# A change to a kernel

A Trainium2 kernel in raw Bass. Each change is traced through the code before it is run; then its result is given, and at the end why.

## The inputs

From the reference program:

~~~python
D_MODEL = 1024
BATCH = 1
SEQ = 1024
DEPTH = 2
CHUNK = 64
HEAD_DIM = 64
POOL_WIDTH = D_MODEL // 4
POOL_WINDOWS = (2, 4, 8, 16)
POOL_GROUPS = len(POOL_WINDOWS)
POOL_GROUP_DIM = POOL_WIDTH // POOL_GROUPS
SWA_HEADS = (3 * D_MODEL // 8) // HEAD_DIM
SWA_KV_HEADS = SWA_HEADS // 3
SWA_GROUP = SWA_HEADS // SWA_KV_HEADS
SWA_WINDOW = 128
SWA_BAND_CHUNKS = SWA_WINDOW // CHUNK
SWA_BAND = SWA_BAND_CHUNKS * CHUNK
FOX_HEADS = (D_MODEL - POOL_WIDTH) // HEAD_DIM - SWA_HEADS
FOX_BLOCK = 128
REL_BUCKETS = 32
REL_MAX_DISTANCE = 128
MEM_LEN = 256
XATTN_HEADS = 4
XATTN_HEAD_DIM = D_MODEL // XATTN_HEADS
D_FF = 4 * D_MODEL
RMS_EPS = 1e-6
NEG_INF = -1e30
IN_WIDTHS = (POOL_WIDTH,
             SWA_HEADS * HEAD_DIM, SWA_KV_HEADS * HEAD_DIM, SWA_KV_HEADS * HEAD_DIM,
             FOX_HEADS * HEAD_DIM, FOX_HEADS * HEAD_DIM, FOX_HEADS * HEAD_DIM, FOX_HEADS)
D_IN = sum(IN_WIDTHS)
MIX_WIDTH = POOL_WIDTH + (SWA_HEADS + FOX_HEADS) * HEAD_DIM
def setup_inputs(seed: int = 0) -> dict:
    key = jax.random.key(seed)
    ks = jax.random.split(key, 24)
    f32 = jnp.float32
    def nrm(k, shape, scale):
        return jax.random.normal(k, shape, f32) * scale
    res = (2.0 * DEPTH) ** -0.5
    return {
        'x': nrm(ks[0], (BATCH, SEQ, D_MODEL), 1.0),
        'mem': nrm(ks[1], (BATCH, MEM_LEN, D_MODEL), 1.0),
        'rel_bias': nrm(ks[2], (REL_BUCKETS, SWA_HEADS), 0.5),
        'g_mix': 1.0 + nrm(ks[3], (DEPTH, D_MODEL), 0.05),
        'w_in': nrm(ks[4], (DEPTH, D_MODEL, D_IN), D_MODEL ** -0.5),
        'fgate_bias': 3.0 + nrm(ks[5], (DEPTH, FOX_HEADS), 0.5),
        'pool_w': nrm(ks[6], (DEPTH, POOL_GROUPS, POOL_GROUP_DIM, POOL_GROUP_DIM), POOL_GROUP_DIM ** -0.5),
        'pool_scale': 1.0 + nrm(ks[7], (DEPTH, POOL_WIDTH), 0.1),
        'sinks': nrm(ks[8], (DEPTH, SWA_HEADS), 1.0),
        'w_out': nrm(ks[9], (DEPTH, MIX_WIDTH, D_MODEL), MIX_WIDTH ** -0.5 * res),
        'g_mem': 1.0 + nrm(ks[10], (DEPTH, D_MODEL), 0.05),
        'g_xattn': 1.0 + nrm(ks[11], (DEPTH, D_MODEL), 0.05),
        'wq_x': nrm(ks[12], (DEPTH, D_MODEL, D_MODEL), D_MODEL ** -0.5),
        'wk_x': nrm(ks[13], (DEPTH, D_MODEL, D_MODEL), D_MODEL ** -0.5),
        'wv_x': nrm(ks[14], (DEPTH, D_MODEL, D_MODEL), D_MODEL ** -0.5),
        'wo_x': nrm(ks[15], (DEPTH, D_MODEL, D_MODEL), D_MODEL ** -0.5 * res),
        'g_ff': 1.0 + nrm(ks[16], (DEPTH, D_MODEL), 0.05),
        'w_ff1': nrm(ks[17], (DEPTH, D_MODEL, D_FF), D_MODEL ** -0.5),
        'w_ff2': nrm(ks[18], (DEPTH, D_FF, D_MODEL), D_FF ** -0.5 * res),
        'g_final': 1.0 + nrm(ks[19], (D_MODEL,), 0.05),
    }
def setup_inputs(seed=0):
    import zlib
    import numpy as np
    out = dict(_drawn_inputs(seed))
    spreads = {}
    factors = {'g_mix': 3.225, 'sinks': 64.0, 'g_mem': 8.0, 'g_xattn': 8.0}
    for name, (base, spread) in spreads.items():
        noise = np.random.default_rng([zlib.crc32(name.encode()), seed]).standard_normal(out[name].shape)
        drawn = base * np.exp(spread * noise) if base else spread * noise
        out[name] = __import__('jax').numpy.asarray(drawn.astype(out[name].dtype))
    for name, factor in factors.items():
        out[name] = (out[name] * factor).astype(out[name].dtype)
    return out
~~~

## The kernel

This version passes the check below. Parts that the changes do not touch are left out, as marked.

~~~python
from contextlib import ExitStack
import numpy as np
import concourse.bass as bass
from concourse import mybir
F32 = mybir.dt.float32
F32R = mybir.dt.float32r
BF16 = mybir.dt.bfloat16
ALU = mybir.AluOpType
ACT = mybir.ActivationFunctionType
AX_X = mybir.AxisListType.X
P = 128
LAYERS = 2
D = 1024
KT = D // P
T = 1024
HALF = 512
TT = T // P
MEM = 256
HD = 64
BANK = 512
NEG = -1e30
EPS = 1e-6
SWA_HEADS, KV_HEADS, FOX_HEADS, X_HEADS = 6, 2, 6, 4
# ... lines 24 to 28 left out
OUT_SLAB, XQ_SLAB, XO_SLAB, FF_SLAB = 32, 40, 48, 56
FF_CHUNKS = 4
SLABS = FF_SLAB + FF_CHUNKS * 16
POOL_ROW, SQ_ROW, SK_ROW, SV_ROW, FQ_ROW, FK_ROW, FV_ROW = 0, 256, 640, 768, 896, 1280, 1664
PAIRS = T // 256
SWA_ITERS, FOX_ITERS = 3, 3
SWA_UNITS, FOX_UNITS, X_UNITS = 2 * PAIRS, 2 * PAIRS, PAIRS
SWA_BANKS, FOX_BANKS, X_BANKS = 2 * PAIRS, 2 * sum(range(1, PAIRS + 1)), PAIRS
FOX_U0 = SWA_ITERS * SWA_UNITS
X_U0 = FOX_U0 + FOX_ITERS * FOX_UNITS
UNITS = X_U0 + X_HEADS * X_UNITS
FOX_B0 = SWA_ITERS * SWA_BANKS
X_B0 = FOX_B0 + FOX_ITERS * FOX_BANKS
BANKS = X_B0 + X_HEADS * X_BANKS
# ... lines 43 to 48 stand in the diff
S = 8
def swa_units():
    return [dict(head=hd, jj=jj, banks=1) for hd in range(2) for jj in range(PAIRS)]
def fox_units():
    return [dict(head=hd, jj=jj, banks=jj + 1) for hd in range(2) for jj in range(PAIRS)]
# ... lines 54 to 56 left out
    at, out = 0, []
# ... lines 58 to 61 left out
def build(nc, x, mem, weights, gate_w, gate_b, gains, mem_gain, pool_w, pool_scale, sinks, rel_bias,
# ... lines 63 to 66 left out
    ctx.enter_context(nc.sbuf_tensor("arena", [P, arena_bytes // 4 + 8], F32))
    def at(name, offset, shape, dt=F32):
        return nc.alloc_sbuf_tensor_at(name, shape, dt, offset=base + offset)
    K = 1024
    H0, G0, B0 = 0, 32 * K, 96 * K
    W0 = 160 * K
    h = at("h", H0, [P, KT * T])
    g_hi = at("g_hi", G0, [P, KT * T], F32R)
    g_lo = at("g_lo", G0 + 32 * K, [P, KT * T], F32R)
    q_stage = at("q_stage", G0, [P, T])
    k_stage = at("k_stage", G0 + 4 * K, [P, T])
# ... lines 78 to 83 stand in the diff
    xq_lo = at("xq_lo", G0 + 24 * K, [P, 2, 2, T], F32R)
    xk_hi = at("xk_hi", G0 + 40 * K, [P, 2, 2, MEM], F32R)
    xk_lo = at("xk_lo", G0 + 44 * K, [P, 2, 2, MEM], F32R)
    xv_hi = at("xv_hi", G0 + 48 * K, [P, 2, 2, MEM], F32R)
    xv_lo = at("xv_lo", G0 + 52 * K, [P, 2, 2, MEM], F32R)
# ... lines 89 to 128 left out
    gate_row0 = at("gate_row0", W0 + 36 * K, [P, T])
    gate_row1 = at("gate_row1", W0 + 24 * K, [P, T])
    small = [W0 + 40 * K]
    def tiny(name, shape, dt=F32):
        n = int(np.prod(shape[1:])) * (2 if dt == BF16 else 4)
        t = at(name, small[0], shape, dt)
        small[0] += (n + 31) // 32 * 32
        assert small[0] <= arena_bytes, (name, small[0])
        return t
# ... lines 138 to 140 left out
    ones = tiny("ones", [P, P])
    gain = tiny("gain", [P, 7 * KT])
    mgain = tiny("mgain", [P, LAYERS * KT])
    pool_wt = tiny("pool_wt", [P, 2, P])
# ... lines 145 to 159 stand in the diff
    onehot_sb = at("onehot_sb", G0 + 5 * K, [BUCKETS, REL])
    ps = ctx.enter_context(nc.psum_tensor("ps", [P, 8 * BANK], F32))
    def bank(b, n=BANK, off=0):
        return ps[:, b * BANK + off:b * BANK + off + n]
# ... lines 164 to 168 left out
    z_bias = nc.dram_tensor("z_bias", [P, SWA_HEADS * 256], F32).ap()
    z_memt = nc.dram_tensor("z_memt", [P, KT * MEM], F32).ap()
    def sem(name):
        return ctx.enter_context(nc.semaphore(name))
# ... lines 173 to 176 left out
    taken = sem("taken")
# ... lines 178 to 205 left out
    band_ready = sem("band_ready")
# ... lines 207 to 212 left out
    xq_high, xq_low = sem("xq_high"), [sem("xq_low0"), sem("xq_low1")]
    xk_high, xk_low = sem("xk_high"), sem("xk_low")
    xv_turned, xv_high, xv_low = sem("xv_turned"), sem("xv_high"), sem("xv_low")
# ... lines 216 to 225 stand in the diff
    t_high = sem("t_high")
    t_low = sem("t_low")
    weighted = sem("weighted")
# ... lines 229 to 234 left out
        ("sp", nc.sync), ("pe", nc.tensor), ("act", nc.scalar), ("dve", nc.vector),
# ... lines 236 to 269 left out
        return S if any(s is c for c in up(COUNTING)) else 0
    def need(s, n):
        return n + credit(s)
    SD = S * 16
    def settle(engine):
        engine.sem_inc(settled[engine.engine], 1)
# ... lines 276 to 298 left out
    def _(sp):
# ... lines 300 to 312 left out
        for dst, src in ((gain[:, :], gains), (mgain[:, :], mem_gain), (pscale[:, :], pool_scale),
# ... lines 314 to 316 left out
            sp.dma_start(dst, src).then_inc(const_in, 16)
# ... lines 318 to 325 left out
        sp.dma_start(z_bias, band_bias[:, :, :].rearrange("p h c -> p (h c)")).then_inc(bias_out, 16)
# ... lines 327 to 333 left out
        with sp.Fori(0, LAYERS) as l:
            sp.wait_ge(product, need(product, 2 * l * SLABS))
# ... lines 336 to 349 left out
            for g in range(KV_HEADS):
                load_twice(first_k[g], SK_ROW + HD * g, k_in)
            for hd in range(2):
                load_twice(swa_q[hd], SQ_ROW + HD * 3 * hd, q_in)
# ... lines 354 to 365 stand in the diff
            with sp.Fori(0, FOX_ITERS) as p:
                sp.wait_ge(v_low, l * 4 + 1 + p)
                sp.dma_start(v_stage[:, :], z_in[bass.ds(FV_ROW + P * p, P), :]).then_inc(v_in, 16)
                for hd in range(2):
# ... lines 370 to 373 left out
                    sp.wait_ge(maxed, need(maxed, 2 * (l * UNITS + FOX_U0 + (p * 2 + hd - 1) * PAIRS)))
                    row = (gate_row0, gate_row1)[hd]
# ... lines 376 to 379 left out
            sp.wait_ge(product, need(product, 2 * (l * SLABS + XQ_SLAB)))
            settle(sp)
            with sp.Fori(0, X_HEADS) as xh:
# ... lines 383 to 388 left out
                for dt in range(2):
                    for dst, src in ((xk_stage, z_mem[bass.ds(xh * 256 + dt * P, P), :]),
                                     (xq_stage, z_q[bass.ds(xh * 256 + dt * P, P), :]),
                                     (xv_stage, z_mem[bass.ds(D + xh * 256 + dt * P, P), :])):
                        sp.dma_start(dst[:, dt, :], src).then_inc(x_in, 16)
# ... lines 394 to 401 left out
    def _(pe):
# ... lines 403 to 407 left out
        def slab(n, par, rhs, ready=None, halves=2, width=HALF):
            pe.wait_ge(w_low[par], S + n - par + 2)
            for half in range(halves):
                pe.wait_ge(taken, need(taken, 2 * n + half - 3))
                for kt in range(KT):
# ... lines 413 to 415 left out
                    hi, lo = rhs(kt, half)
# ... lines 417 to 440 left out
        for hd in range(SWA_HEADS):
# ... lines 442 to 464 left out
        def scores_dense(o, qt, khi, klo, width, masked):
            for c in range(0, width, BANK):
                w = min(BANK, width - c)
                mm(o[:, c:c + w], qt, khi[:, c:c + w], start=True, stop=False)
                last = mm(o[:, c:c + w], qt, klo[:, c:c + w], start=False,
                          stop=not (masked is not None and c + w == width))
            if masked is not None:
                last = mm(o[:, width - 256:width], ident_b[:, :], masked, start=False, stop=True)
# ... lines 473 to 483 stand in the diff
            pe.wait_ge(maxed, need(maxed, t - 1))
            scores_dense(bank(2 * a, width), qk[:, 3 * hd, j * P:(j + 1) * P],
                         qk[:, 3 * hd + 1, 0:width], qk[:, 3 * hd + 2, 0:width], width,
                         causal[:, a, :]).then_inc(scores, 1)
        def cross_scores(u, a, t):
# ... lines 489 to 495 left out
            last.then_inc(scores, 1)
        def turn(o, slot, col, source=probs):
            return nc.tensor.transpose(o, source[:, slot, col:col + P], ident[:, :])
# ... lines 499 to 506 stand in the diff
                last = turn(bank(b, P, 3 * P), s0, 0)
            return last
        def dense_turn(u, k, bk, tb, source=probs):
            b, s0 = 4 + bk % 2, 2 * (k % 2)
# ... lines 511 to 514 left out
        def swa_weigh(u, k, bk, tb):
            jj, hd, o = u["jj"], u["head"], 6 + k % 2
# ... lines 517 to 548 left out
        def attention(units, numbers, count, scores_of, turn_of, weigh, before, values_in, hook):
            n, firsts = len(units), first_banks(units)
            def score(u0, i, k, a):
                if a == 0 and k % PAIRS == 0:
                    before(i, k)
                scores_of(units[k % n], a, 2 * u0 + 2 * k + a)
            def turn_bank(u0, b0, k, tb):
                bk = firsts[k % n] + k // n * firsts[n] + tb
                if tb == 0:
                    pe.wait_ge(probs_ready, 2 * (u0 + k) + 2)
                pe.wait_ge(t_low, need(t_low, b0 + bk - 1))
                turn_of(units[k % n], k, bk, tb).then_inc(turned, 1)
            def iteration(i, more):
                u0, b0 = (pe.snap(x) for x in numbers(i))
                limit = n + 2 if more else n
                for k, u in enumerate(units):
                    for tb in range(max(2, u["banks"])):
                        if 1 <= tb + 1 < u["banks"]:
                            turn_bank(u0, b0, k, tb + 1)
                        if tb < 2 and k + 2 < limit:
                            score(u0, i, k + 2, tb)
                        if tb == 0:
                            values_in(i, k)
                            pe.wait_ge(out_taken, need(out_taken, u0 + k - 1))
                        if tb < u["banks"]:
                            pe.wait_ge(t_low, need(t_low, b0 + firsts[k] + tb + 1))
                            weigh(u, k, firsts[k] + tb, tb).then_inc(weighted, 1)
                    hook(i, k, more, b0 + firsts[k + 1])
                    if k + 1 < n or more:
                        turn_bank(u0, b0, k + 1, 0)
            u0, b0 = (pe.snap(x) for x in numbers(0))
            for k in range(2):
                for a in range(2):
                    score(u0, 0, k, a)
            turn_bank(u0, b0, 0, 0)
            with pe.Fori(0, count - 1) as i:
                iteration(i, True)
            iteration(count - 1, False)
# ... lines 587 to 594 left out
        with pe.Fori(0, LAYERS) as l:
# ... lines 596 to 648 left out
            def fox_hook(i, k, more, banks):
# ... lines 650 to 682 left out
            def cross_hook(i, k, more, banks):
# ... lines 684 to 723 left out
    def _(act):
        go = nc.scalar.activation
        def split_high(n, par):
# ... lines 727 to 729 left out
            go(w_hi[:, par, :], w_stage[:, par, :], ACT.Copy).then_inc(w_high, 1)
        def store(n, par, dst, width=T):
            act.wait_ge(taken, need(taken, 2 * n + 2))
            act.dma_start(dst, spill[:, par, 0:width]).then_inc(spilled[par], 16)
        def gain_and_square(q, kt, half, which):
# ... lines 735 to 740 left out
            go(squares[:, half, :], h[:, c], ACT.Square).then_inc(squared, 1)
        def inverse_roots(k):
            for half in range(2):
                act.wait_ge(stats, 2 * k + half + 1)
                go(squares[:, half, :], bank(6 + half), ACT.Ln, scale=1.0 / D).then_inc(log_ms, 1)
# ... lines 746 to 749 left out
        def updated(l, first, norm_base, which):
            with act.Fori(0, 4) as pair:
# ... lines 752 to 754 left out
                for par in range(2):
                    for half in range(2):
                        act.wait_ge(taken, need(taken, 2 * n + 2 * par + half + 1))
                        gain_and_square(q + 2 * par + half, i + par, half, which)
                    split_high(n + 2 + par, par)
        def high_bank(k, bk, b0, width):
# ... lines 761 to 779 stand in the diff
                if kind == "cross":
                    dst = b_hi[:, bass.ds(col + 2 * hd * T, 2 * T)].rearrange("p (d t) -> p d t", d=2)
                    go(dst[:, :, jj * 256:(jj + 1) * 256],
# ... lines 783 to 788 left out
            def high_output(u0, col, k):
                if kind != "cross":
                    rows = slice(64 * units[k]["head"], 64 * units[k]["head"] + 64)
                    act.wait_ge(out_taken, need(out_taken, u0 + k + 1))
# ... lines 793 to 799 stand in the diff
                        if tb < u["banks"]:
                            high_bank(k, firsts[k] + tb, b0, bank_width(kind, u))
# ... lines 802 to 808 stand in the diff
                    if k == n - 1:
# ... lines 810 to 818 stand in the diff
            iteration(count - 1, False)
        act.wait_ge(mtok_in, 16)
        for t in range(2):
            go(spill[:, t, :], mem_tok[:, t, :], ACT.Square, accum_out=mstat[:, t:t + 1])\
                .then_inc(mem_sq, 1)
        act.wait_ge(mem_step, 1)
        go(mstat[:, 4:6], mstat[:, 2:4], ACT.Ln).then_inc(mem_step, 1)
        act.wait_ge(mem_step, 2)
        go(mstat[:, 6:8], mstat[:, 4:6], ACT.Exp, scale=-0.5).then_inc(mem_step, 1)
        for hd in range(SWA_HEADS):
            act.wait_ge(rel_done, hd + 1)
            go(rel_rows[:, hd, :], bank(hd, REL), ACT.Copy, scale=8.0).then_inc(rel_copied, 1)
# ... lines 831 to 842 left out
        with act.Fori(0, LAYERS) as l:
            act.wait_ge(mem_in, 16 * (l + 1))
            for kt in range(KT):
                go(mem_hi[:, kt, :], mem_t[:, kt, :], ACT.Copy,
                   scale=mgain[:, bass.ds(l * KT + kt, 1)]).then_inc(mem_high, 1)
            act.wait_ge(gate_in, 16 * (l + 1))
            act.wait_ge(gate_split, 4 * l + 2)
            go(gate_wt[:, :, 0:FOX_HEADS], gate_stage[:, :, :], ACT.Copy).then_inc(gate_split, 1)
# ... lines 851 to 865 left out
            go(gate_y[zr, :], gate_x[zr, :], ACT.Abs).then_inc(gate_step, 1)
            act.wait_ge(gate_step, gs + 5)
            go(gate_y[zr, :], gate_y[zr, :], ACT.Exp, scale=-1.0).then_inc(gate_step, 1)
            act.wait_ge(gate_step, gs + 6)
            go(gate_y[zr, :], gate_y[zr, :], ACT.Ln, bias=1.0).then_inc(gate_step, 1)
# ... lines 871 to 875 left out
            for g in range(2):
                for half in range(2):
                    act.wait_ge(pool_mixed, 4 * l + 2 * g + half + 1)
                    settle(act)
                    go(b_hi[:, g * T + half * HALF:g * T + (half + 1) * HALF], bank(6 + half),
                       ACT.Copy, scale=pscale[:, bass.ds(2 * l + g, 1)]).then_inc(pool_high, 1)
            with act.Fori(4, INS) as i:
                projections(i)
            def split_q(count, slot, stage=q_stage, loads=1):
                act.wait_ge(q_in, 32 * (count + loads))
                go(qk[:, slot, :], stage[:, :], ACT.Copy).then_inc(q_high, 1)
            def split_k(count, slot, stage=k_stage, loads=1):
                act.wait_ge(k_in, 32 * (count + loads))
                go(qk[:, slot, :], stage[:, :], ACT.Copy).then_inc(k_high, 1)
            def copy_v(count, stage=v_stage):
                act.wait_ge(v_turned, count + 1)
                go(stage[:, :], ps[:, 4 * BANK:6 * BANK], ACT.Copy).then_inc(v_copied, 1)
            def split_v(count, stage=v_stage):
                act.wait_ge(v_copied, count + 1)
# ... lines 895 to 902 left out
            act.wait_ge(spilled[1], SD + 16 * (l * SPILLS[1] + PROJECTED[1]))
            def swa_hook(i, k, more):
# ... lines 905 to 913 stand in the diff
            split_v(l * 4 + 1)
            def fox_hook(i, k, more):
# ... lines 916 to 918 left out
                elif more:
                    if k in (2, 6):
                        split_q(l * 12 + 8 + 2 * i + k // PAIRS, 3 * (k // PAIRS))
                    if k in (3, 7):
                        split_k(l * 8 + 4 + 2 * i + k // PAIRS, 3 * (k // PAIRS) + 1)
                    if k == 5:
                        copy_v(l * 4 + 2 + i)
                    if k == FOX_UNITS:
# ... lines 927 to 934 stand in the diff
                i = 2 * pair
                n = act.snap(l * SLABS + XQ_SLAB + i)
                for par in range(2):
                    store(n + par, par, z_q[bass.ds((i + par) * P, P), :])
                    split_high(n + 2 + par, par)
            def split_xq(number, slot, dt):
                go(xq_hi[:, slot, dt, :], xq_stage[:, dt, :], ACT.Copy).then_inc(xq_high, 1)
            def split_xk(number, slot):
                act.wait_ge(x_in, 96 * (number + 1))
                go(xk_hi[:, slot], xk_stage[:, :, :], ACT.Copy).then_inc(xk_high, 1)
# ... lines 945 to 948 left out
            def cross_hook(i, k, more):
# ... lines 950 to 959 left out
            for dt in range(2):
                split_xq(l * 4, 0, dt)
# ... lines 962 to 970 stand in the diff
                with act.Fori(0, 4) as pair:
                    j = 2 * pair
                    n = act.snap(l * SLABS + FF_SLAB + c * 16 + j)
                    f = act.snap(l * 64 + c * 16 + 2 * j)
# ... lines 975 to 990 left out
        for t in range(TT):
# ... lines 992 to 994 left out
            go(out_rows[:, t % 2, 0:HALF], bank(2 * (t % 2)), ACT.Copy).then_inc(fin_copied[0], 1)
    @block.vector
    def _(dve):
        v = nc.vector
        def gained_low(q, kt, half, which):
            c = bass.ds(kt * T + half * HALF, HALF)
            dve.wait_ge(g_high, q + 1)
            v.scalar_tensor_tensor(g_lo[:, c], h[:, c], gain[:, bass.ds(which * KT + kt, 1)],
                                   g_hi[:, c], ALU.mult, ALU.subtract).then_inc(g_low, 1)
        def clear_sums(k):
            v.memset(rstd[:, :], D * EPS / P).then_inc(cleared, 1)
        def newton_steps(k):
            for half in range(2):
                r, s = rstd[:, half * HALF:(half + 1) * HALF], squares[:, half, :]
                dve.wait_ge(rsq0, 2 * k + half + 1)
                v.scalar_tensor_tensor(s, r, -0.5, r, ALU.mult, ALU.mult).then_inc(newton, 1)
# ... lines 1011 to 1015 left out
            for half in range(2):
                r, s = rstd[:, half * HALF:(half + 1) * HALF], squares[:, half, :]
                dve.wait_ge(newton, 4 * k + half + 3)
                v.scalar_tensor_tensor(r, s, 1.5, r, ALU.add, ALU.mult).then_inc(normed, 1)
            dve.wait_ge(normed, 2 * k + 2)
        def scaled(dst, n, par, half):
            dve.wait_ge(product, need(product, 2 * n + half + 1))
            v.tensor_tensor(dst, bank(2 * par + half), rstd[:, half * HALF:(half + 1) * HALF],
                            ALU.mult).then_inc(taken, 1)
        def add_pair(l, first, i, norm_base=None, which=None):
# ... lines 1026 to 1028 left out
            for par in range(2):
                for half in range(2):
                    c = bass.ds((i + par) * T + half * HALF, HALF)
                    dve.wait_ge(product, need(product, 2 * n + 2 * par + half + 1))
                    v.tensor_tensor(h[:, c], h[:, c], bank(2 * par + half), ALU.add)\
                        .then_inc(taken, 1)
                    if norm_base is not None:
                        gained_low(q + 2 * par + half, i + par, half, which)
        def low_bank(bk, b0, width):
# ... lines 1038 to 1090 stand in the diff
                o = 6 + k % 2
                if kind == "cross":
                    jj = units[k]["jj"]
                    dve.wait_ge(o_high, v0 + k + 1)
# ... lines 1095 to 1098 left out
                    return
                rows = slice(64 * units[k]["head"], 64 * units[k]["head"] + 64)
                dve.wait_ge(o_half, v0 + k + 1)
# ... lines 1102 to 1114 stand in the diff
                    for tb in range(max(2, u["banks"])):
# ... lines 1116 to 1136 stand in the diff
            iteration(count - 1, False)
        dve.wait_ge(mem_sq, 2)
        v.tensor_scalar(mstat[:, 2:4], mstat[:, 0:2], 1.0 / D, EPS, ALU.mult, ALU.add)\
# ... lines 1140 to 1145 left out
        v.scalar_tensor_tensor(tmp, r0, -0.5, r0, ALU.mult, ALU.mult).then_inc(mem_step, 1)
        dve.wait_ge(mem_step, 4)
        v.tensor_tensor(tmp, tmp, ms, ALU.mult).then_inc(mem_step, 1)
        dve.wait_ge(mem_step, 5)
        v.scalar_tensor_tensor(r0, tmp, 1.5, r0, ALU.add, ALU.mult).then_inc(mem_step, 1)
# ... lines 1151 to 1155 left out
        for kt in range(KT):
# ... lines 1157 to 1163 left out
            if kt == 0:
                dve.wait_ge(band_in, 16)
                for rows, cols in ((slice(0, 64), slice(0, 64)), (slice(0, 64), slice(192, 256)),
                                   (slice(64, 128), slice(0, 128))):
                    v.memset(band_bias[rows, :, cols], NEG).then_inc(band_masked, 1)
        gained_low(15, 7, 1, 0)
        with dve.Fori(0, LAYERS) as l:
# ... lines 1171 to 1235 left out
            v.tensor_tensor(gx, ps[zr, 4 * BANK:6 * BANK], gy, ALU.add).then_inc(gate_step, 1)
            dve.wait_ge(gate_step, gs + 2)
            v.tensor_tensor(gx, gx, rstd[zr, :], ALU.mult).then_inc(gate_step, 1)
            dve.wait_ge(gate_step, gs + 3)
            v.tensor_scalar(gx, gx, gbias[zr, bass.ds(l, 1)], None, ALU.add).then_inc(gate_step, 1)
# ... lines 1241 to 1249 left out
            v.tensor_scalar(gy, gx, -8.0, None, ALU.mult).then_inc(gate_step, 1)
# ... lines 1251 to 1255 left out
            for g in range(2):
                for half in range(2):
                    c = slice(g * T + half * HALF, g * T + (half + 1) * HALF)
                    dve.wait_ge(pool_high, 4 * l + 2 * g + half + 1)
                    v.scalar_tensor_tensor(b_lo[:, c], bank(6 + half),
                                           pscale[:, bass.ds(2 * l + g, 1)], b_hi[:, c],
                                           ALU.mult, ALU.subtract).then_inc(pool_low, 1)
# ... lines 1263 to 1268 left out
            def low_k(count, slot, stage):
                low_keys(dve, v, count, slot, stage)
            def low_v(count, stage=v_stage):
                dve.wait_ge(v_high, count + 1)
                v.tensor_tensor(values[:, :, :, HD:P],
# ... lines 1274 to 1285 stand in the diff
                low_q(l * 12 + hd, 4 + hd, swa_q[hd])
            low_v(l * 4, swa_v)
            dve.wait_ge(bias_in, 32 * (l + 1))
# ... lines 1289 to 1302 stand in the diff
            def row_ready(i, k):
                dve.wait_ge(row_in[k // PAIRS % 2], 16 * (l * FOX_ITERS + i + k // FOX_UNITS + 1))
            def fox_hook(i, k, more):
                if k == -1:
                    low_q(l * 12 + 7, 3, q_stage)
                    low_k(l * 8 + 3, 4, k_stage)
                elif more and k == FOX_UNITS:
                    low_v(l * 4 + 2 + i)
# ... lines 1311 to 1318 stand in the diff
                add_pair(l, OUT_SLAB, i, 16, 3 * l + 1)
            newton_steps(3 * l + 1)
            settle(dve)
# ... lines 1322 to 1337 left out
            def cross_hook(i, k, more):
# ... lines 1339 to 1344 left out
            low_xk(l * 4, 0)
            for dt in range(2):
                low_xq(l * 4, 0, dt)
# ... lines 1348 to 1355 stand in the diff
                i = 2 * pair
                add_pair(l, XO_SLAB, i, 32, 3 * l + 2)
            newton_steps(3 * l + 2)
            settle(dve)
            def ff1(c):
                with dve.Fori(0, 4) as pair:
# ... lines 1362 to 1364 left out
                    for par in range(2):
                        for half in range(2):
# ... lines 1367 to 1369 left out
                            dve.wait_ge(taken, need(taken, 2 * (n + par) + half + 1))
# ... lines 1371 to 1383 left out
        for half in range(2):
            for kt in range(KT):
                c = slice(half * HALF, (half + 1) * HALF)
                v.scalar_tensor_tensor(final_t[:, kt, c], h[:, kt * T + half * HALF:
                                                             kt * T + (half + 1) * HALF],
                                       gain[:, 6 * KT + kt:6 * KT + kt + 1], rstd[:, c],
                                       ALU.mult, ALU.mult).then_inc(fin_ready, 1)
# ... lines 1391 to 1396 left out
    def _(pool):
# ... lines 1398 to 1417 left out
        def outputs(units, numbers, count, first_column, hook):
            def iteration(i, more):
                v0, col = pool.snap(numbers(i)), first_column + i * T
# ... lines 1421 to 1451 left out
        with pool.Fori(0, LAYERS) as l:
            with pool.Fori(0, INS) as i:
                split_low(pool.snap(l * SLABS + 2 * i + 3), 1)
            def swa_hook(i, k, more):
                if k in (3, 7) and more:
                    low_queries(pool, g, l * 12 + 2 * (i + 1) + k // PAIRS, 4 + k // PAIRS, swa_q[0])
            def fox_hook(i, k, more):
                if k in (2, 6) and more:
                    low_queries(pool, g, l * 12 + 8 + 2 * i + k // PAIRS, 3 * (k // PAIRS), q_stage)
                if k in (3, 7) and more:
                    count = l * 8 + 4 + 2 * i + k // PAIRS
# ... lines 1463 to 1465 left out
                    pool.wait_ge(k_low, count + 1)
# ... lines 1467 to 1500 left out
            pool.wait_ge(cleared, 3 * l + 4)
            settle(pool)
            with pool.Fori(0, 4) as pair:
# ... lines 1504 to 1513 stand in the diff
    rel = np.arange(REL) - 255
    half, exact = BUCKETS // 2, BUCKETS // 4
    n = np.abs(rel)
# ... lines 1517 to 1532 left out
def kernel(x, mem, rel_bias, g_mix, w_in, fgate_bias, pool_w, pool_scale, sinks, w_out, g_mem,
# ... lines 1534 to 1540 left out
        for hd in (i, i + 3):
# ... lines 1542 to 1544 left out
    for l in range(LAYERS):
# ... lines 1546 to 1549 left out
        for c in range(FF_CHUNKS):
            part = slice(c * 1024, (c + 1) * 1024)
# ... lines 1552 to 1578 left out
~~~

## The check

Each version is built for the chip and then run in the instruction-level simulator with its race detector on. The run must end, and the outputs must be finite and agree with the reference within bounds. A version can fail by a data race, a semaphore race, a deadlock, NaN or inf, wrong values, a read of memory that it has not written, or a refusal by the build. The simulator fills memory that was never written with NaN and refuses most reads of bytes that still belong to an earlier tile.

## Change 1, to the kernel above

~~~diff
--- before.py
+++ after.py
@@ -43,6 +43,7 @@
 SELF_UNITS = X_U0
 POOL_STEPS = (11, 24)
 GATE_STEPS = 10
+BAND_STEPS = 2 + 4 * SWA_ITERS
 PROJECTED = (INS - 2, INS)
 SPILLS = (INS + 2, INS + 4)
 NORMS = 48
@@ -78,6 +79,8 @@
     qk = at("qk", G0 + 8 * K, [P, 6, T], F32R)
     values = at("values", G0 + 32 * K, [P, TT, 2, P], F32R)
     probs = at("probs", G0 + 40 * K, [P, 4, T])
+    swa_bias = at("swa_bias", G0, [P, 2, 3 * 256])
+    head_bias = [probs[:, 2 + hd, 512:512 + 257] for hd in range(2)]
     turned_hi = at("turned_hi", G0 + 56 * K, [P, 2, BANK], F32R)
     turned_lo = at("turned_lo", G0 + 60 * K, [P, 2, BANK], F32R)
     xq_hi = at("xq_hi", G0 + 8 * K, [P, 2, 2, T], F32R)
@@ -145,15 +148,11 @@
     pscale = tiny("pscale", [P, LAYERS * 2])
     pcount = tiny("pcount", [P, 2, pad])
     sink_all = tiny("sink_all", [P, LAYERS * SWA_HEADS])
-    sink = tiny("sink", [P, 2])
-    sink8 = tiny("sink8", [P, 2])
     gbias = tiny("gbias", [P, LAYERS])
     row_max = tiny("row_max", [P, 4])
     neg_max = tiny("neg_max", [P, 4])
     row_sum = tiny("row_sum", [P, 4])
     row_inv = tiny("row_inv", [P, 4])
-    sink_arg = tiny("sink_arg", [P, 4])
-    sink_exp = tiny("sink_exp", [P, 4])
     mstat = tiny("mstat", [P, 8])
     rel_sb = at("rel_sb", G0, [BUCKETS, SWA_HEADS])
     rel_x = at("rel_x", G0 + 1 * K, [BUCKETS, SWA_HEADS, P])
@@ -216,10 +215,7 @@
     scores = sem("scores")
     maxed = sem("maxed")
     max_ready = sem("max_ready")
-    sink_ready = sem("sink_ready")
-    sink_done = sem("sink_done")
     exped = sem("exped")
-    totaled = sem("totaled")
     inverted = sem("inverted")
     probs_ready = sem("probs_ready")
     turned = sem("turned")
@@ -354,12 +350,14 @@
             sp.dma_start(swa_v[:, :], z_in[SV_ROW:SV_ROW + P, :]).then_inc(v_in, 16)
             sp.wait_ge(product, need(product, 2 * (l * SLABS + 2 * INS - 1)))
             for part in range(2):
-                sp.dma_start(probs[:, part, 256:T], z_bias[:, part * 768:(part + 1) * 768])\
+                sp.dma_start(swa_bias[:, part, :], z_bias[:, part * 768:(part + 1) * 768])\
                   .then_inc(bias_in, 16)
             with sp.Fori(1, SWA_ITERS) as i:
                 for hd in range(2):
                     sp.wait_ge(q_low, l * 12 + 2 * i + hd)
                     load_twice(swa_q[0], SQ_ROW + HD * 3 * hd + HD * i, q_in)
+            sp.wait_ge(band_ready, BAND_STEPS * (l + 1))
+            settle(sp)
             for par in range(2):
                 sp.wait_ge(spilled[par], SD + 16 * (l * SPILLS[par] + PROJECTED[par]))
             settle(sp)
@@ -473,11 +471,11 @@
             return last
         def swa_scores(u, a, t):
             j, hd = 2 * u["jj"] + a, u["head"]
-            k0 = max(0, P * (j - 1))
+            k0, lo = max(0, P * (j - 1)), P if j == 0 else 0
             pe.wait_ge(maxed, need(maxed, t - 1))
-            scores_dense(bank(2 * a, 256), qk[:, 4 + hd, j * P:(j + 1) * P],
-                         qk[:, 2 * hd, k0:k0 + 256], qk[:, 2 * hd + 1, k0:k0 + 256], 256, None)\
-                .then_inc(scores, 1)
+            scores_dense(bank(2 * a, 256 - lo, lo), qk[:, 4 + hd, j * P:(j + 1) * P],
+                         qk[:, 2 * hd, k0:k0 + 256 - lo], qk[:, 2 * hd + 1, k0:k0 + 256 - lo],
+                         256 - lo, None).then_inc(scores, 1)
         def fox_scores(u, a, t):
             j, hd = 2 * u["jj"] + a, u["head"]
             width = 256 * (u["jj"] + 1)
@@ -499,8 +497,7 @@
         def swa_turn(u, k, bk, tb):
             b, jj = 4 + bk % 2, u["jj"]
             s0 = 2 * (k % 2)
-            own = 0 if jj == 0 else P
-            turn(bank(b, P, 0), s0, own)
+            turn(bank(b, P, 0), s0, P)
             turn(bank(b, P, P), s0 + 1, 0)
             last = turn(bank(b, P, 2 * P), s0 + 1, P)
             if jj:
@@ -761,19 +758,16 @@
             act.wait_ge(turned, need(turned, b0 + bk + 1))
             act.wait_ge(weighted, need(weighted, b0 + bk - 1))
             go(turned_hi[:, bk % 2, 0:width], bank(4 + bk % 2, width), ACT.Copy).then_inc(t_high, 1)
-        def attention(kind, units, numbers, count, scale, width_of, first_column, columns, hook):
+        def attention(kind, units, numbers, count, scale, span_of, first_column, columns, hook):
             n, firsts = len(units), first_banks(units)
             source = xprobs if kind == "cross" else probs
-            def exponentials(u0, v0, k, a):
-                slot, w = 2 * (k % 2) + a, width_of(units[k % n], a)
+            def exponentials(u0, k, a):
+                slot, (lo, hi) = 2 * (k % 2) + a, span_of(units[k % n], a)
                 act.wait_ge(max_ready, 2 * u0 + 2 * k + a + 1)
-                src = bank(2 * a, w) if kind == "cross" else probs[:, slot, 0:w]
-                go(source[:, slot, 0:w], src, ACT.Exp, bias=neg_max[:, slot:slot + 1], scale=scale,
+                dst = source[:, slot, lo:hi]
+                go(dst, bank(2 * a, hi) if kind == "cross" else dst, ACT.Exp,
+                   bias=neg_max[:, slot:slot + 1], scale=scale,
                    accum_out=row_sum[:, slot:slot + 1]).then_inc(exped, 1)
-                if kind == "swa" and a == 1:
-                    act.wait_ge(sink_ready, v0 + k + 1)
-                    go(sink_exp[:, slot - 1:slot + 1], sink_arg[:, slot - 1:slot + 1], ACT.Exp)\
-                        .then_inc(sink_done, 1)
             def output(u0, b0, col, k):
                 hd, jj, o = units[k]["head"], units[k]["jj"], 6 + k % 2
                 act.wait_ge(weighted, need(weighted, b0 + firsts[k + 1]))
@@ -793,7 +787,7 @@
                     go(b_hi[rows, bass.ds(col + units[k]["jj"] * 256, 256)], y_tile[rows, k % 2, :],
                        ACT.Copy).then_inc(y_high, 1)
             def iteration(i, more):
-                u0, b0, v0 = (act.snap(x) for x in numbers(i))
+                u0, b0 = (act.snap(x) for x in numbers(i))
                 col = act.snap(first_column + i * columns) if more else first_column + i * columns
                 for k, u in enumerate(units):
                     for tb in range(max(2, u["banks"])):
@@ -802,7 +796,7 @@
                         if tb == 0 and k:
                             output(u0, b0, col, k - 1)
                         if tb < 2 and (k + 1 < n or more):
-                            exponentials(u0, v0, k + 1, tb)
+                            exponentials(u0, k + 1, tb)
                         if tb == 1 and k:
                             high_output(u0, col, k - 1)
                     hook(i, k, more)
@@ -810,9 +804,9 @@
                         output(u0, b0, col, k)
                         high_output(u0, col, k)
                 hook(i, n, more)
-            u0, b0, v0 = (act.snap(x) for x in numbers(0))
+            u0, b0 = (act.snap(x) for x in numbers(0))
             for a in range(2):
-                exponentials(u0, v0, 0, a)
+                exponentials(u0, 0, a)
             hook(0, -1, True)
             with act.Fori(0, count - 1) as i:
                 iteration(i, True)
@@ -905,9 +899,8 @@
                 if k in (3, 7) and more:
                     split_q(l * 12 + 2 * (i + 1) + k // PAIRS, 4 + k // PAIRS, swa_q[0])
             attention("swa", swa_units(),
-                      lambda i: (l * UNITS + i * SWA_UNITS, l * BANKS + i * SWA_BANKS,
-                                 (l * SWA_ITERS + i) * SWA_UNITS),
-                      SWA_ITERS, HD ** -0.5, swa_width, 2 * T, T, swa_hook)
+                      lambda i: (l * UNITS + i * SWA_UNITS, l * BANKS + i * SWA_BANKS),
+                      SWA_ITERS, HD ** -0.5, swa_span, 2 * T, T, swa_hook)
             split_q(l * 12 + 6, 0)
             split_k(l * 8 + 2, 1)
             copy_v(l * 4 + 1)
@@ -927,8 +920,8 @@
                         split_v(l * 4 + 2 + i)
             attention("fox", fox_units(),
                       lambda i: (l * UNITS + FOX_U0 + i * FOX_UNITS,
-                                 l * BANKS + FOX_B0 + i * FOX_BANKS, 0),
-                      FOX_ITERS, HD ** -0.5, dense_width, 5 * T, T, fox_hook)
+                                 l * BANKS + FOX_B0 + i * FOX_BANKS),
+                      FOX_ITERS, HD ** -0.5, dense_span, 5 * T, T, fox_hook)
             updated(l, OUT_SLAB, 16, 1 + 3 * l)
             inverse_roots(3 * l + 1)
             with act.Fori(0, 4) as pair:
@@ -962,9 +955,8 @@
             split_xv(l * 4, 0)
             act.wait_ge(spilled[1], SD + 16 * (l + 1) * SPILLS[1])
             attention("cross", cross_units(),
-                      lambda i: (l * UNITS + X_U0 + i * 2 * X_UNITS, l * BANKS + X_B0 + i * 2 * X_BANKS,
-                                 0),
-                      X_HEADS // 2, 256 ** -0.5, lambda u, a: MEM, 0, 4 * T, cross_hook)
+                      lambda i: (l * UNITS + X_U0 + i * 2 * X_UNITS, l * BANKS + X_B0 + i * 2 * X_BANKS),
+                      X_HEADS // 2, 256 ** -0.5, lambda u, a: (0, MEM), 0, 4 * T, cross_hook)
             updated(l, XO_SLAB, 32, 2 + 3 * l)
             inverse_roots(3 * l + 2)
             def ff1(c):
@@ -1038,53 +1030,37 @@
             dve.wait_ge(t_high, need(t_high, b0 + bk + 1))
             v.tensor_tensor(turned_lo[:, bk % 2, 0:width], bank(4 + bk % 2, width),
                             turned_hi[:, bk % 2, 0:width], ALU.subtract).then_inc(t_low, 1)
-        def attention(kind, units, numbers, count, scale, width_of, columns, row_ready, hook):
+        def attention(kind, units, numbers, count, scale, span_of, columns, row_ready, hook):
             n, firsts = len(units), first_banks(units)
             source = xprobs if kind == "cross" else probs
             def maxima(u0, b0, k, a):
                 u, slot = units[k % n], 2 * (k % 2) + a
-                t, w = 2 * u0 + 2 * k + a, width_of(u, a)
+                t, (lo, hi) = 2 * u0 + 2 * k + a, span_of(u, a)
                 dve.wait_ge(turned, need(turned, b0 + firsts[max(0, k - 1)]))
                 dve.wait_ge(scores, need(scores, t + 1))
                 if kind == "cross":
-                    v.tensor_reduce(row_max[:, slot:slot + 1], bank(2 * a, w), AX_X, ALU.max)\
+                    v.tensor_reduce(row_max[:, slot:slot + 1], bank(2 * a, hi), AX_X, ALU.max)\
                         .then_inc(maxed, 1)
                     return
-                hd = u["head"]
-                if kind == "swa":
-                    add = probs[:, 2, 256 + 256 * hd + 256 - w:256 + 256 * hd + 256]
-                    least = sink8[:, hd:hd + 1]
-                else:
-                    add, least = (gate_row0, gate_row1)[hd][:, 0:w], 3 * NEG
+                row = head_bias[u["head"]] if kind == "swa" else (gate_row0, gate_row1)[u["head"]]
                 settle(dve)
-                v.tensor_tensor_reduce(probs[:, slot, 0:w], ps[:, 2 * a * BANK:2 * a * BANK + w],
-                                       add, 1.0, least, ALU.add, ALU.max,
+                v.tensor_tensor_reduce(probs[:, slot, lo:hi], bank(2 * a, hi - lo, lo), row[:, lo:hi],
+                                       1.0, 3 * NEG, ALU.add, ALU.max,
                                        row_max[:, slot:slot + 1]).then_inc(maxed, 1)
-            def negate(u0, s0, k, a):
+            def negate(u0, k, a):
                 slot = 2 * (k % 2) + a
                 dve.wait_ge(maxed, need(maxed, 2 * u0 + 2 * k + a + 1))
                 v.tensor_scalar(neg_max[:, slot:slot + 1], row_max[:, slot:slot + 1], -scale, None,
                                 ALU.mult).then_inc(max_ready, 1)
-                if kind == "swa" and a == 1:
-                    s = slice(slot - 1, slot + 1)
-                    hd = units[k % n]["head"]
-                    dve.wait_ge(max_ready, 2 * u0 + 2 * k + 2)
-                    v.tensor_scalar(sink_arg[:, s], neg_max[:, s],
-                                    sink[:, hd:hd + 1], None, ALU.add)\
-                        .then_inc(sink_ready, 1)
-            def normalize(u0, s0, k):
+            def normalize(u0, k):
                 s = slice(2 * (k % 2), 2 * (k % 2) + 2)
                 dve.wait_ge(exped, need(exped, 2 * u0 + 2 * k + 2))
-                if kind == "swa":
-                    dve.wait_ge(sink_done, s0 + k + 1)
-                    v.tensor_tensor(row_sum[:, s], row_sum[:, s], sink_exp[:, s], ALU.add)\
-                        .then_inc(totaled, 1)
-                    dve.wait_ge(totaled, s0 + k + 1)
                 v.reciprocal(row_inv[:, s], row_sum[:, s]).then_inc(inverted, 1)
                 dve.wait_ge(inverted, u0 + k + 1)
                 for a in range(2):
-                    slot, w = 2 * (k % 2) + a, width_of(units[k % n], a)
-                    v.tensor_scalar(source[:, slot, 0:w], source[:, slot, 0:w],
+                    slot, (lo, hi) = 2 * (k % 2) + a, span_of(units[k % n], a)
+                    p = source[:, slot, lo:min(hi, 256) if kind == "swa" else hi]
+                    v.tensor_scalar(p, p,
                                     row_inv[:, slot:slot + 1], None, ALU.mult)\
                         .then_inc(probs_ready, 1)
             def output(v0, col, k):
@@ -1102,13 +1078,13 @@
                 dve.wait_ge(y_low, need(y_low, v0 + k - 1))
                 v.tensor_tensor(y_tile[rows, k % 2, :], ps[0:64, o * BANK:o * BANK + 256],
                                 o_low[rows, k % 2, :], ALU.add).then_inc(out_taken, 1)
-            def prepare(i, u0, b0, s0, k, a):
+            def prepare(i, u0, b0, k, a):
                 if a == 0 and k % PAIRS == 0:
                     row_ready(i, k)
                 maxima(u0, b0, k, a)
-                negate(u0, s0, k, a)
+                negate(u0, k, a)
             def iteration(i, more):
-                u0, b0, v0, s0 = (dve.snap(x) for x in numbers(i))
+                u0, b0, v0 = (dve.snap(x) for x in numbers(i))
                 col = i * columns
                 for k, u in enumerate(units):
                     ahead = k + 1 < n or more
@@ -1116,21 +1092,21 @@
                         now = (tb,) if u["banks"] > 1 else (0, 1) if tb == 0 else ()
                         for a in now:
                             if a < 2 and ahead:
-                                prepare(i, u0, b0, s0, k + 1, a)
+                                prepare(i, u0, b0, k + 1, a)
                         if tb < u["banks"]:
                             low_bank(firsts[k] + tb, b0, bank_width(kind, u))
                         if tb == 0 and k:
                             output(v0, col, k - 1)
                     if ahead:
-                        normalize(u0, s0, k + 1)
+                        normalize(u0, k + 1)
                     hook(i, k, more)
                     if k == n - 1:
                         output(v0, col, k)
                 hook(i, n, more)
-            u0, b0, v0, s0 = (dve.snap(x) for x in numbers(0))
+            u0, b0, v0 = (dve.snap(x) for x in numbers(0))
             for a in range(2):
-                prepare(0, u0, b0, s0, 0, a)
-            normalize(u0, s0, 0)
+                prepare(0, u0, b0, 0, a)
+            normalize(u0, 0)
             hook(0, -1, True)
             with dve.Fori(0, count - 1) as i:
                 iteration(i, True)
@@ -1274,12 +1250,14 @@
                                 stage[:, :].rearrange("p (t h d) -> p t h d", t=TT, h=2),
                                 values[:, :, :, 0:HD], ALU.subtract).then_inc(v_low, 1)
             def head_constants(i, hd):
-                v.tensor_copy(probs[:, 2, 256 + 256 * hd:512 + 256 * hd],
-                              probs[:, hd, bass.ds(256 + 256 * i, 256)]).then_inc(band_ready, 1)
+                v.tensor_copy(head_bias[hd][:, 0:256], swa_bias[:, hd, bass.ds(256 * i, 256)])\
+                    .then_inc(band_ready, 1)
                 one = sink_all[:, bass.ds(l * SWA_HEADS + SWA_ITERS * hd + i, 1)]
-                v.tensor_copy(sink[:, hd:hd + 1], one).then_inc(band_ready, 1)
-                v.tensor_scalar(sink8[:, hd:hd + 1], one, 8.0, None, ALU.mult)\
+                v.tensor_scalar(head_bias[hd][:, 256:257], one, 8.0, None, ALU.mult)\
                     .then_inc(band_ready, 1)
+            dve.wait_ge(taken, need(taken, 2 * (l * SLABS + OUT_SLAB)))
+            for a in range(2):
+                v.memset(bank(2 * a, 1, 256), 0.0).then_inc(band_ready, 1)
             for g in range(KV_HEADS):
                 low_k(l * 8 + g, 2 * g, first_k[g])
             for hd in range(2):
@@ -1289,14 +1267,14 @@
             for hd in range(2):
                 head_constants(0, hd)
             def constants_ready(i, k):
-                dve.wait_ge(band_ready, 3 * (2 * (l * SWA_ITERS + i) + k // PAIRS + 1))
+                dve.wait_ge(band_ready, l * BAND_STEPS + 4 * i + 2 * (k // PAIRS) + 4)
             def swa_hook(i, k, more):
                 if k in (3, 7) and more:
                     head_constants(i + 1, k // PAIRS)
             attention("swa", swa_units(),
                       lambda i: (l * UNITS + i * SWA_UNITS, l * BANKS + i * SWA_BANKS,
-                                 l * SELF_UNITS + i * SWA_UNITS, (l * SWA_ITERS + i) * SWA_UNITS),
-                      SWA_ITERS, HD ** -0.5, swa_width, 0, constants_ready, swa_hook)
+                                 l * SELF_UNITS + i * SWA_UNITS),
+                      SWA_ITERS, HD ** -0.5, swa_span, 0, constants_ready, swa_hook)
             low_q(l * 12 + 6, 0, q_stage)
             low_k(l * 8 + 2, 1, k_stage)
             low_v(l * 4 + 1)
@@ -1311,8 +1289,8 @@
             attention("fox", fox_units(),
                       lambda i: (l * UNITS + FOX_U0 + i * FOX_UNITS,
                                  l * BANKS + FOX_B0 + i * FOX_BANKS,
-                                 l * SELF_UNITS + FOX_U0 + i * FOX_UNITS, 0),
-                      FOX_ITERS, HD ** -0.5, dense_width, 0, row_ready, fox_hook)
+                                 l * SELF_UNITS + FOX_U0 + i * FOX_UNITS),
+                      FOX_ITERS, HD ** -0.5, dense_span, 0, row_ready, fox_hook)
             clear_sums(3 * l + 1)
             with dve.Fori(0, 4) as pair:
                 i = 2 * pair
@@ -1348,8 +1326,8 @@
             low_xv(l * 4, 0)
             attention("cross", cross_units(),
                       lambda i: (l * UNITS + X_U0 + i * 2 * X_UNITS, l * BANKS + X_B0 + i * 2 * X_BANKS,
-                                 (l * 4 + 2 * i) * X_UNITS, 0),
-                      X_HEADS // 2, 256 ** -0.5, lambda u, a: MEM, 4 * T, lambda i, k: None,
+                                 (l * 4 + 2 * i) * X_UNITS),
+                      X_HEADS // 2, 256 ** -0.5, lambda u, a: (0, MEM), 4 * T, lambda i, k: None,
                       cross_hook)
             clear_sums(3 * l + 2)
             with dve.Fori(0, 4) as pair:
@@ -1504,10 +1482,10 @@
                 i = 2 * pair
                 update_pair(l, SLABS - 8, 48, i)
     ctx.close()
-def swa_width(u, a):
-    return P if u["jj"] == 0 and a == 0 else 256
-def dense_width(u, a):
-    return 256 * (u["jj"] + 1)
+def swa_span(u, a):
+    return (P if u["jj"] == 0 and a == 0 else 0), 257
+def dense_span(u, a):
+    return 0, 256 * (u["jj"] + 1)
 def bank_width(kind, u):
     return 384 if kind == "swa" and u["jj"] == 0 else BANK
 def bucket_one_hot():
~~~

### Trace

1. Hunks in order.
- `BAND_STEPS = 2 + 4 * SWA_ITERS` = 14.
- New views: `swa_bias` at G0, 6 KiB, and `head_bias[hd]` = `probs` slots 2 and 3, columns 512..768.
- Tiles `sink`, `sink8`, `sink_arg`, `sink_exp` and semaphores `sink_ready`, `sink_done`, `totaled` go.
- SP: the bias DMA goes to `swa_bias`; new wait on `band_ready` and a `settle`.
- PE: the j = 0 scores go to columns 128..255; `swa_turn` always takes column 128.
- ACT: spans replace widths, the sink exponential goes, and `numbers` gives two values.
- DVE: the row operand has 257 columns, the sum fixup goes, and `numbers` gives three values.
- DVE: `head_constants` has two steps; memsets hit PSUM banks 0 and 2, column 256; `constants_ready` has a new formula.
- `swa_span` and `dense_span` replace the width functions.

2. Placement. `swa_bias` is 2*768*4 = 6144 bytes, G0..G0+6K. It overlaps `q_stage` (G0..4K), `k_stage` (4K..8K) and the start of `g_hi`, but not `qk` at 8K. `head_bias` ends at column 768 of 1024. Swa probabilities use columns 0..256, so the two do not meet. Fox reaches columns 512 and up of slots 2 and 3 at its unit 3, after all swa reads on DVE.

3. Does the bias DMA overwrite `g_hi` while slabs still read it? It waits `product` at 2*(l*SLABS + 2*INS - 1), so every slab but the last of the projections is complete. `PROJECTED = (INS - 2, INS)` fits even slabs from tokens (two pool slabs unspilled) and odd slabs from memory, and `z_mem` is what the odd ones would fill. The last, odd slab then reads memory operands and not `g`. The slab dispatch is left out. The old target lay in `g_lo`, which the token slabs read alongside `g_hi`, so the same set of readers is covered. `first_k`, `swa_q` and `swa_v` have unseen addresses, but are loaded before this wait, while `g` is live.

4. Can fox loads into `q_stage` overwrite `swa_bias` early? SP first runs `sp.wait_ge(band_ready, BAND_STEPS * (l + 1))`. Increments per layer: two memsets, then two heads times two steps at i = 0, 1, 2, giving 2 + 12 = 14. The last comes from `head_constants(2, 1)` at loop i = 1, k = 7. All increments come from the DVE, which the Trainium skill gives as strict FIFO, so the value 14 (28 in layer 1) covers every copy.

5. Could that wait deadlock? The query reloads for i = 1, 2 are issued before it. The printed ACT and pool swa hooks need only those. Fox queries, keys and values are taken after swa by `split_q(l * 12 + 6, 0)` and `copy_v(l * 4 + 1)`. The threshold is reached before swa iteration 2 starts, so even a value prefetch during that final iteration has its load available. No cycle.

6. `constants_ready`, layer 0:
- i = 0, k = 0 wants 4: memsets 2 plus head 0's 2.
- i = 0, k = 4 wants 6: both heads, issued.
- i = 0, k = 8 wants 8: the hook at k = 3 made it 8.
- i = 1, k = 4 wants 10: after the k = 7 hook it is 10.
- i = 1, k = 8 wants 12: the k = 3 hook makes it 12.
- i = 2, k = 4 wants 14: reached at i = 1, k = 7.
Layer 1 adds 14 everywhere. Each wait covers copies already issued on the same queue, so none blocks the DVE against itself.

7. Is `head_bias[0]` replaced while still needed? At hook k = 3, `prepare` for k = 4 has run, and head 0's units are 0..3. Each `negate` waits on `maxed`, so those reads are complete. At hook k = 7, `prepare` for k = 8 has read head 0's new row and head 1's units are finished.

8. Column 256. `v.memset(bank(2 * a, 1, 256), 0.0)` writes fp32 zeros, legal for VectorE in PSUM. Before it, DVE waits `taken` for 32 slabs of the layer, two increments each, so banks 0..3 are free. Projections precede swa on ACT too, where the spill waits follow them. Swa score matmuls write at most columns 0..255. Does `start=True` destroy the zero? By the Trainium skill's PSUM page, the first matmul of a group clears written-bits over the bank but not data. The zero therefore lasts through all three swa iterations; turns use banks 4 and 5, outputs 6 and 7.

9. Can the first score matmul meet the memset in the same bank? The score matmuls read `qk[:, 4 + hd]` and `qk[:, 2 * hd + 1]`, which DVE's `low_q` and `low_k` write after the memsets in a strict FIFO. PE's `before` is left out, but the operand needs a wait on that product, so the memset is past. The bytes are disjoint as well. Later score writes wait `maxed` at t - 1, which covers the previous DVE read of that bank.

10. Spans. For j = 0, lo = 128: keys 0..127 go to columns 128..255, DVE reads `bank(0, 129, 128)` with row columns 128..256, ACT exponentiates 128..256, normalization stops at 256, and PE turns column 128. For j = 1, k0 = 0 and the span is 0..257. For j = 7, k0 = 768 with 256 keys. Every column read was written. Fox spans equal the old widths; cross is (0, 256).

11. Arithmetic. Column 256 holds 0 + 8*sink, and scale 1/8 gives exp(sink - max). The row maximum includes it, as `sink8` did as initial value, so no exponent is positive. `accum_out` includes the sink once; the removed addition and its `totaled` wait match. `exped` still orders ACT's sum before `reciprocal`.

12. The old copy read `probs[:, hd, bass.ds(256 * i, 256)]` although its DMA filled columns 256 and up. That is a one-head shift in the removed code. The new pair is consistent: `swa_bias[:, hd, 256*i]` holds z_bias head 3*hd + i, matching the query row `HD * 3 * hd + HD * i` and sink index `SWA_ITERS * hd + i`. This moves values toward the reference, though it leaves slight doubt about the left-out bias layout.

13. Names and arity. ACT unpacks two values from all three lambdas, DVE three. Printed code holds no remaining use of a removed name. `head_bias` is an access pattern sliced again, as `scores_dense` slices `bank(...)`. In-place exponential and in-place scaling read and write identical ranges.

14. Weighing. No fault was found. The riskiest new access is the persistent zero in column 256 of banks 0 and 2. It is closed by the `taken` wait, the memsets' place ahead of `low_k`, the `band_ready` threshold and data surviving `start=True`. The reuse of `q_stage` bytes is closed by the wait for 14. What remains is unseen addresses and the bias indexing of step 12. The forecast is a pass.

Verdict before the run: it passes the check (chance of passing: 85 in 100).

### Result

The version passed the check.

## Why change 1 passed

A near version failed with a data race:

~~~text
PsumBankConflict: PSUM bank conflict (core 0): DVE WRITE(ps) and the earlier PE WRITE(ps) both use PSUM bank 0, partitions 0-31, and nothing orders them: the earlier instruction is PE instruction #1286 and engine DVE is only synchronized with PE instructions through #1284.
Prior Instruction I-1421 :  PE Matmult out=[dt.float32@ps_set+128:[[4096, 128], [1, 128]]] in=[dt.float32r@qk_54_set+1024:[[6144, 128], [1, 128]], dt.float32r@qk_54_set+4096:[[6144, 128], [1, 128]]] start_tensor_calc=False stop_tensor_calc=True tile_size=(128, 128) tile_position=(0, 0)  update:S[scores]++1
[cut]
~~~

From that version to this one:

~~~diff
--- before.py
+++ after.py
@@ -1256,4 +1256,7 @@
                 v.tensor_scalar(head_bias[hd][:, 256:257], one, 8.0, None, ALU.mult)\
                     .then_inc(band_ready, 1)
+            dve.wait_ge(taken, need(taken, 2 * (l * SLABS + OUT_SLAB)))
+            for a in range(2):
+                v.memset(bank(2 * a, 1, 256), 0.0).then_inc(band_ready, 1)
             for g in range(KV_HEADS):
                 low_k(l * 8 + g, 2 * g, first_k[g])
@@ -1264,9 +1267,6 @@
             for hd in range(2):
                 head_constants(0, hd)
-            dve.wait_ge(taken, need(taken, 2 * (l * SLABS + OUT_SLAB)))
-            for a in range(2):
-                v.memset(bank(2 * a, 1, 256), 0.0).then_inc(band_ready, 1)
             def constants_ready(i, k):
-                dve.wait_ge(band_ready, l * BAND_STEPS + 4 * i + 2 * (k // PAIRS) + 6)
+                dve.wait_ge(band_ready, l * BAND_STEPS + 4 * i + 2 * (k // PAIRS) + 4)
             def swa_hook(i, k, more):
                 if k in (3, 7) and more:
~~~

The tightest place is the zero in column 256 of banks 0 and 2. Here it is written after the projections leave those banks and before PE's first score matmul. `dve.wait_ge(taken, need(taken, 2 * (l * SLABS + OUT_SLAB)))` gives the first bound. The second comes from placing the memsets ahead of `low_k` and `low_q` on the DVE, whose queue a skill page gives as strict FIFO. The first scores read `qk` slot 1, which `low_k(l * 8 + g, 2 * g, first_k[g])` fills for g = 0. The PE wait for it is left out.

The near version put the same memsets after `low_k`, `low_q` and `head_constants`, so PE could already be released. Its message names that pair: a DVE write against matmul I-1421, output at element 128 with 128 columns, operands at `qk` offsets 1024 (slot 1) and 4096 (slot 4). That is the j = 0 low-key matmul. DVE was synchronized with PE only through #1284, and the matmul is #1286.

The message supplies the checker's rule: accesses by two engines to one bank and partition group need an order. Columns 128..255 and column 256 are disjoint, yet the bank is shared; the PSUM page likewise counts disjoint columns as a collision. The zero then survives because `start=True` clears written-bits, not data.

On a chip. No chip run of this version is shown, and a pass in the simulator leaves that open.

The trace in hindsight. The forecast was right. Step 9 decided it: the memsets precede `low_k` on the DVE, and the low keys release the first score matmul. Step 8 supplied the other bound and the survival of the zero. Step 12 is false. The removed copy reads `probs[:, hd, bass.ds(256 + 256 * i, 256)]`, and its DMA filled `probs[:, part, 256:T]`, so the removed code had no one-head shift. Old and new both take head 3*hd + i, and the change does not move values toward the reference by that route. The forecast did not rest on the shift. The recount gives 14 `band_ready` increments per layer and thresholds of 4, 6, 8, 10, 12 and 14. Steps 3, 5 and 9 rest on left-out lines: which slabs read memory operands, the hooks' load order, and PE's `before`. The simulator pass settles the doubts about unseen addresses and the new bias layout for the checker.

To carry over. When an engine adds a write to a PSUM bank and partition group that matmuls use, check that it is ordered after the matmuls before it there and that the next one is ordered after it, by a wait on the write or, as here, on an operand that the same engine computes after it, even if the columns are disjoint.
